# A change to a kernel

A Trainium2 kernel in raw Bass. Each change is traced through the code before it is run; then its result is given, and at the end why.

## The inputs

From the reference program:

~~~python
D_MODEL = 1024
BATCH = 1
SEQ = 1024
DEPTH = 2
DEC_BATCH = 8
DEC_SEQ = 16
PAST_LEN = 1024
CHUNK = 64
N_EVEN = (DEPTH + 1) // 2
N_ODD = DEPTH // 2
EPS = 1e-6
CONV_W = 4
NEG_INF = -1e30
LRU_WIDTH = D_MODEL // 2
LRU_HEADS = 8
LRU_BLOCK = LRU_WIDTH // LRU_HEADS
LRU_C = 8.0
HEAD_DIM = 64
ATT_HEADS = (D_MODEL // 2) // HEAD_DIM
ATT_KV_HEADS = 2
ATT_GROUP = ATT_HEADS // ATT_KV_HEADS
WINDOW = 128
ROT_DIM = HEAD_DIM // 4
ROPE_THETA = 500000.0
ATT_WIDTH = ATT_HEADS * HEAD_DIM
KV_WIDTH = ATT_KV_HEADS * HEAD_DIM
EVEN_IN = 2 * LRU_WIDTH + ATT_WIDTH + 2 * KV_WIDTH + ATT_WIDTH
EVEN_MIX = LRU_WIDTH + ATT_WIDTH
EVEN_SPLITS = (LRU_WIDTH, 2 * LRU_WIDTH, 2 * LRU_WIDTH + ATT_WIDTH,
               2 * LRU_WIDTH + ATT_WIDTH + KV_WIDTH, 2 * LRU_WIDTH + ATT_WIDTH + 2 * KV_WIDTH)
GDN_DK = 128
GDN_DV = 128
GDN_HEADS = D_MODEL // GDN_DV
GDN_KW = GDN_HEADS * GDN_DK
GDN_VW = GDN_HEADS * GDN_DV
GDN_CONV_CH = 2 * GDN_KW + GDN_VW
~~~

The reference program's inputs, by name, type and shape:

~~~text
x_prompt: float32 [1, 1024, 1024]
x_sample: float32 [8, 16, 1024]
state_lru_conv: float32 [1, 8, 3, 512]
state_lru_h: float32 [1, 8, 512]
cache_swa_k: float32 [1, 8, 128, 2, 64]
cache_swa_v: float32 [1, 8, 128, 2, 64]
state_gdn_conv: float32 [1, 8, 3, 3072]
state_gdn_s: float32 [1, 8, 8, 128, 128]
c_prompt: float32 [1, 1024]
c_sample: float32 [8, 1024]
ev_mod_w: float32 [1, 1024, 3072]
ev_mod_b: float32 [1, 3072]
ev_norm_pre: float32 [1, 1024]
ev_norm_post: float32 [1, 1024]
ev_w_in: float32 [1, 1024, 2304]
lru_conv_w: float32 [1, 4, 512]
lru_conv_b: float32 [1, 512]
lru_w_a: float32 [1, 8, 64, 64]
lru_b_a: float32 [1, 512]
lru_w_x: float32 [1, 8, 64, 64]
lru_b_x: float32 [1, 512]
lru_lambda: float32 [1, 512]
swa_sinks: float32 [1, 8]
ev_w_out: float32 [1, 1024, 1024]
od_mod_w: float32 [1, 1024, 3072]
od_mod_b: float32 [1, 3072]
od_norm_pre: float32 [1, 1024]
od_norm_post: float32 [1, 1024]
od_w_in: float32 [1, 1024, 4112]
gdn_conv_w: float32 [1, 4, 3072]
gdn_a_log: float32 [1, 8]
gdn_dt_bias: float32 [1, 8]
gdn_head_norm: float32 [1, 128]
od_w_out: float32 [1, 1024, 1024]
~~~

## The kernel

This version passes the check below. Parts that the changes do not touch are left out, as marked.

~~~python
from contextlib import ExitStack
import numpy as np
import concourse.bass as bass
from concourse import mybir
F32 = mybir.dt.float32
ALU = mybir.AluOpType
ACT = mybir.ActivationFunctionType
AX = mybir.AxisListType
P = 128
D = 1024
KT = D // P
SEQ, NS, DS = 1024, 8, 16
NT = SEQ // P + 1
TOK = NT * P
# ... lines 15 to 17 left out
H = 8
HD = 64
TAPS = 4
PRE = TAPS - 1
# ... lines 22 to 24 left out
EPS = 1e-6
# ... lines 26 to 28 left out
def wait(eng, sem, value):
    eng.wait_ge(sem, value)
    if not isinstance(value, int):
        eng.sem_inc(PASSED[eng.engine], 1)
PASSED = {}
BA_GROUPS = 4
GROUPS, GB = 12, 9
# ... lines 36 to 43 left out
SLOTS = ([3, 3, 2, 3, 2, 3, 2, 3] + [3, 3] + [3, 3]
         + [2, 2] + [2, 2, 2] * 2 + [2, 2, 3] * 3 + [2, 2, 2] + [2, 2, 4]
         + [4, 4, 4])
TAIL = len(SLOTS) - 4
# ... lines 48 to 52 left out
def products(p):
    for i in range(*SPANS[p]):
        if i < UPPER:
            yield 0, GROUPS * 8 - UPPER + i
        else:
# ... lines 58 to 63 stand in the diff
class Count:
    def __init__(self, eng, sem):
        self.eng, self.sem, self.n, self.base = eng, sem, 0, 0
        self.last = sem, 0
    def mark(self, ins):
        self.n += 1
        self.last = self.sem, self.base + self.n
        return ins.then_inc(self.sem, 1)
    def tell(self, ins, sem, value):
        self.last = sem, value
        return ins.then_inc(sem, 1)
    def sync(self):
        wait(self.eng, *self.last)
# ... lines 77 to 88 left out
def nine(eng, count, body):
    c0 = count.n if count else 0
    body(0, 0, 0)
    per = count.n - c0 if count else 0
    body(1, 1, 0)
    body(2, 0, 1)
    with eng.Fori(1, 3) as i:
        if count:
            count.base = (i - 1) * (2 * per)
        body(i * 2 + 1, 1, i)
        body(i * 2 + 2, 0, i + 1)
    if count:
        count.base = 0
        count.n = c0 + 7 * per
    body(7, 1, 3)
    body(8, 0, 4)
def past(t, n):
    return not isinstance(t, int) or t >= n
# ... lines 107 to 111 left out
def encoder(nc, I, O):
    ctx = ExitStack()
    with ctx:
        sem_made = {}
        def sem(name):
            if name not in sem_made:
                sem_made[name] = ctx.enter_context(nc.semaphore(name))
            return sem_made[name]
        ARENA = 53200
        mem = ctx.enter_context(nc.sbuf_tensor("mem", [P, ARENA], F32))
        psum = ctx.enter_context(nc.psum_tensor("psum", [P, 8, 512], F32))
        at = [0]
        def take(*shape):
            n = int(np.prod(shape))
            ap = mem[:, at[0]:at[0] + n]
            at[0] += n
            assert at[0] <= ARENA, at[0]
            if len(shape) > 1:
                names = "abcd"[:len(shape)]
                ap = ap.rearrange(f"p ({' '.join(names)}) -> p {' '.join(names)}",
                                  **{k: s for k, s in zip(names[1:], shape[1:])})
            return ap
        HT = take(KT, TOK)
        YT = take(KT, TOK)
        ident = take(P)
        gate = take(2, D)
# ... lines 138 to 140 left out
        stat = take(16)
        halfneg = take(8)
        fixed_end = at[0]
        X = take(NT, D)
        x_end = at[0]
        def tok(ap, t):
            return ap[:, :, bass.ds(t * P, P)]
        wout_at = at[0]
        wout = take(KT, D)
        yst, xh = take(2, KT, P), take(2, D)
        oj, otmp = take(D), take(D)
# ... lines 152 to 157 left out
        at[0] = wout_at
# ... lines 159 to 176 left out
        at[0] = ring_at
# ... lines 178 to 190 left out
        mx, m2, nm, es, den, d2, rd = (take(8) for _ in range(7))
        att_end = at[0]
# ... lines 193 to 199 stand in the diff
        IDc, LMc = take(32), take(5, 32)
        RR, VN, QE, SP = take(P), take(P), take(P), take(P)
        RR8, VN8, QE8 = take(P), take(P), take(P)
        SQJ, halfpos = take(P), take(NT)
        assert at[0] <= wout_at
        at[0] = wout_at
        wr = take(4, KT, P)
        s1_at = at[0]
        S1 = take(3, TOK)
# ... lines 209 to 214 stand in the diff
        VM = take(2, P)
        KQS = take(2, P)
# ... lines 217 to 219 left out
        hc_at = at[0]
# ... lines 221 to 225 left out
        CB1 = take(3 * H, 1 + NS, PRE)
        assert at[0] <= ARENA
        OO = VB
        at[0] = s1_at
        Z, Z1, Z2, GR = take(2, TOK), take(2, TOK), take(2, TOK), take(3, TOK)
        wba = take(KT, 40)
# ... lines 232 to 245 stand in the diff
        block = ctx.enter_context(nc.Block())
        B = lambda b: psum[:, b, :]
        @block.sync
        def _(sp):
            PASSED[sp.engine] = sem("sp_passed")
            for ap, name in ((ident, "ident"), (cT, "cT"), (npre, "npre")):
                sp.dma_start(ap, I[name]).then_inc(sem("const_in"), 16)
            def mod_rows(l):
# ... lines 254 to 259 left out
                for g in range(4):
                    sp.dma_start(sel[32 * g:32 * g + 9], I["sel"]).then_inc(sem("modb_in"), 16)
                sp.dma_start(npost, I["npost"][l:l + 1, :].broadcast_to([P, D])
                             ).then_inc(sem("modb_in"), 16)
            def mod_loads(l, n):
                if n >= 2:
                    sp.wait_ge(sem("mod_mm"), 6 * l + n - 1)
                sp.dma_start(mw[l][:, n % 2], I["modw"][l, n]).then_inc(sem(f"mw_in{n % 2}"), 16)
            for q, (a, b) in enumerate(X_PIECES):
                sp.dma_start(X[:, a:b], I["x"][:, a:b]).then_inc(sem(f"x_in{q}"), 16)
# ... lines 270 to 323 left out
            sp.dma_start(wout[:, 0:wo_d], I["wout"][0, :, 0:wo_d]).then_inc(sem("wout_in"), 16)
# ... lines 325 to 327 left out
            sp.wait_ge(sem("out0"), 64)
            sp.wait_ge(sem("kout"), 32)
            sp.dma_start(wout[:, wo_d:], I["wout"][0, :, wo_d:]).then_inc(sem("wout_in"), 16)
# ... lines 331 to 333 left out
            sp.wait_ge(sem("x1_done"), NT)
# ... lines 335 to 350 left out
            for q in range(4):
                r = slice(32 * q, 32 * q + 32)
                sp.dma_start(LMc[r], I["lmask"][0:32, 0:5, 0:32]).then_inc(sem("l1_in"), 16)
                sp.dma_start(IDc[r], I["ident"][0:32, 0:32]).then_inc(sem("l1_in"), 16)
# ... lines 355 to 373 left out
            for i in range(3):
                sp.wait_ge(sem("pj_mm"), 3 * i + 3)
                weights(1, ORDER[i])
            def head(h, ahead):
                if not (isinstance(h, int) and h == 0):
# ... lines 379 to 384 stand in the diff
                    sp.wait_ge(sem("pj_mm"), 12 * h + 12)
                    weights(h + 1, 3)
                    sp.wait_ge(sem("eq_ready"), 3 * h + 3)
                    rows(h + 1)
                for i in range(3):
                    if ahead > 1:
                        sp.wait_ge(sem("pj_mm"), 12 * h + 3 * i + 15)
                        weights(h + 2, ORDER[i])
                    if i == 1:
                        sp.wait_ge(sem("sample_dve"), 6 * h + SAMPLE_DVE["state"])
                        sp.dma_start(O["ss"][bass.ds(h, 1)].rearrange("a p s v -> p (a s) v"), SS1
                                     ).then_inc(sem("ss_out"), 16)
                sp.wait_ge(sem("st_ready"), 8 * h + 8)
                sp.dma_start(O["sp"][bass.ds(h, 1)].rearrange("a p v -> p (a v)"), SP
# ... lines 399 to 426 stand in the diff
            sp.wait_ge(sem("ss_out"), 16 * H)
            sp.wait_ge(sem("out1"), 16)
        @block.gpsimd
        def _(pool):
            c = Count(pool, sem("pool_own"))
            PASSED[pool.engine] = sem("pool_passed")
            c.mark(pool.memset(halfneg, -0.5))
            c.sync()
            def norm(l, t, slot):
                T = l * NT + t
                st = lambda q: stat[:, 3 * slot + q:3 * slot + q + 1]
                wait(pool, sem("n_ss"), T + 1)
                c.mark(pool.tensor_scalar(st(1), st(0), 1.0 / D, EPS, ALU.mult, ALU.add))
                c.sync()
                pool.tensor_tensor(st(2), st(1), halfneg[:, 0:1], ALU.pow).then_inc(sem("n_rs"), 1)
# ... lines 442 to 454 left out
            def stage(t):
                if not (isinstance(t, int) and t == 0):
                    wait(pool, sem("qkv_mm"), t)
                pool.tensor_copy(hst, tok(HT, t)).then_inc(sem("hst_ready"), 1)
            def window(t):
# ... lines 460 to 463 left out
                pool.tensor_copy(kw, kT[:, bass.ds(t * P, 2 * P)]).then_inc(sem("kw_ready"), 1)
                if not (isinstance(t, int) and t == 0):
                    wait(pool, sem("pv_mm"), 4 * t)
                pool.tensor_copy(vw, V[:, bass.ds(t, 2)]).then_inc(sem("vw_ready"), 1)
# ... lines 468 to 470 left out
            wait(pool, sem("out0"), 32)
            c.mark(pool.memset(kT[:, 0:P], 0.0))
# ... lines 473 to 498 stand in the diff
            pool.memset(U1[:, :, 0:PRE], 0.0).then_inc(sem("u1_zero"), 1)
            def staged(h):
                wait(pool, sem("dve_step"), DVE_STEP["ca_ready"])
                c.tell(pool.tensor_copy(HCn, CA[:, :, :, bass.ds(h, 1)].rearrange("p q t a -> p q (t a)")),
                       sem("hcn_ready"), h + 1)
            def compact(h):
# ... lines 505 to 509 left out
                c.tell(i, sem("eec_ready"), h + 1)
                c.sync()
            def hist1(h, i):
# ... lines 513 to 515 left out
                pool.tensor_copy(CB1[:, bass.ds(h * 3 + m, 1), 0], U1[:, i:i + 1, SEQ:US]
                                 ).then_inc(sem("hist1"), 1)
# ... lines 518 to 520 left out
                ), sem("hist1"), 6 * h + 2 * i + 2)
# ... lines 522 to 571 left out
            def head(h, ahead=True):
                rest(h, ahead)
                scan(h, ahead)
                if ahead:
                    front(h + 1)
# ... lines 577 to 582 left out
            for i in range(3):
                hist1(0, i)
            compact(0)
            c.sync()
# ... lines 587 to 596 stand in the diff
            def mm(*a, **k):
                return pe.matmul(*a, **k)
            def tr(out, in_, n=P):
                return pe.transpose(out, in_, ident[0:n, 0:n])
            def mod_chunk(l, n, slot, turn, bank):
                pe.wait_ge(sem(f"mw_in{slot}"), 16 * (3 * l + 1) + 16 * turn)
# ... lines 603 to 664 left out
            def gates(m):
                first = isinstance(m, int) and m == 0
# ... lines 667 to 694 left out
            def att(t):
                first = isinstance(t, int) and t == 0
                sample = isinstance(t, int) and t == NT - 1
# ... lines 698 to 727 left out
                def turn(u):
# ... lines 729 to 753 left out
                for u in range(1, 4):
                    turn(u)
# ... lines 756 to 760 left out
            att(7)
# ... lines 762 to 779 stand in the diff
            pe.wait_ge(sem("out_ev"), NT)
# ... lines 781 to 793 left out
            def product(h, j):
# ... lines 795 to 797 left out
                if k == 0:
                    if n == 0:
                        pe.wait_ge(sem(f"w1_in{m}"), 16 * h + 16)
                    if g < 2:
                        if not (isinstance(h, int) and h == 0):
                            pe.wait_ge(sem("z_ev"), 3 * h + g - 1)
                    elif g < 11:
                        pe.wait_ge(sem("pj_ev"), 9 * h + g - 1)
                    else:
                        pe.wait_ge(sem("z_ev"), 3 * h + 1)
                x = mm(B(g % 2)[:, 0:NC], wr[:, m, k], HT[:, k, n * NC:(n + 1) * NC],
                       start=(k == 0), stop=(k == KT - 1))
                if k == KT - 1:
                    x.then_inc(sem("pj_mm"), 1)
# ... lines 812 to 814 left out
            def fill(h, p, ahead):
# ... lines 816 to 821 stand in the diff
                        a = col(m, k)[:, r]
                        x = mm(B(bank)[r, 32 * k:32 * k + 32], a, a, start=True, stop=True)
                return x
            def transposes(bank, m, ks, name, at=0):
                for i, k in enumerate(ks):
                    x = tr(at_(bank, at + i), col(m, k))
# ... lines 828 to 832 left out
            def gram_k(h):
                pe.wait_ge(sem("s1_ready"), 3 * h + 1)
                if not (isinstance(h, int) and h == 0):
                    pe.wait_ge(sem("sample_dve"), 6 * h)
                gram_tiles(5, 0).then_inc(sem("gc_mm"), 1)
            def gram_q(h):
                first = isinstance(h, int) and h == 0
                pe.wait_ge(sem("s1_ready"), 3 * h + 2)
# ... lines 841 to 847 stand in the diff
            def rest(h, ahead):
                first = isinstance(h, int) and h == 0
                lo, hi = range(4), range(4, 8)
                L = 6 * h
# ... lines 852 to 860 stand in the diff
                        pairs(4, 0, 1, (8,), "gq_mm", 2)
                    elif n == 2:
                        pairs(2, 0, 0, lo, "gram_mm")
                    elif n == 3:
# ... lines 865 to 879 left out
                for lv in range(1, 5):
                    n = NT if lv < 4 else NT - 1
                    wait(pe, sem("lv_ready"), 4 * h + lv)
                    if lv == 1:
                        wait(pe, sem("x0_ready"), h + 1)
                    else:
                        wait(pe, sem("n_ev1"), L + lv - 1)
# ... lines 887 to 938 left out
            def scan(h, ahead):
                for k in range(8):
# ... lines 941 to 946 left out
                            pe.wait_ge(sem("sample_dve"), 6 * h + SAMPLE_DVE["kqs"])
# ... lines 948 to 963 left out
                        pe.wait_ge(sem("sample_dve"), 6 * h + SAMPLE_DVE["r"])
                        mm(at_(4, 0), YF[:, 8], RR8, start=True, stop=True).then_inc(sem("sample_mm"), 1)
                    elif k == 3:
                        pe.wait_ge(sem("sample_dve"), 6 * h + SAMPLE_DVE["vn"])
# ... lines 968 to 971 left out
                    mm(at_(6, 2), KD[:, k], VN, start=True, stop=True).then_inc(sem("kv_mm"), 1)
# ... lines 973 to 976 left out
                    mm(at_(7, 1), EQ[:, k], VN, start=True, stop=True).then_inc(sem("o_mm"), 1)
                    if k == 4:
                        pe.wait_ge(sem("sample_dve"), 6 * h + SAMPLE_DVE["vm"])
                        pe.wait_ge(sem("sample_dve"), 6 * h + SAMPLE_DVE["o"])
# ... lines 981 to 984 left out
                    elif k == 6:
                        pe.wait_ge(sem("sample_dve"), 6 * h + SAMPLE_DVE["state"])
# ... lines 987 to 989 left out
            def outputs(h, n, ks, bank):
                pe.wait_ge(sem("on_ready"), 3 * h + n + 1)
                for i, k in enumerate(ks):
                    x = tr(at_(bank, i), OO[:, k])
                x.then_inc(sem("o_tp"), 1)
            def head(h, ahead=True):
                rest(h, ahead)
                scan(h, ahead)
# ... lines 998 to 1008 stand in the diff
            for q in range(3):
# ... lines 1010 to 1012 left out
            i.then_inc(sem("col_tr"), 1)
# ... lines 1014 to 1027 stand in the diff
            PASSED[act.engine] = sem("act_passed")
            wait(act, sem("const_in"), 48)
            act.activation(ctmp, cT, ACT.Tanh, scale=0.5).then_inc(sem("act_step"), 1)
            def square(l, t, slot):
                if l or past(t, 1):
                    wait(act, sem("n_ss"), l * NT + t)
                act.activation(oj, X[:, bass.ds(t, 1)].rearrange("p a d -> p (a d)"), ACT.Square,
                               accum_out=stat[:, 3 * slot:3 * slot + 1]).then_inc(sem("n_ss"), 1)
# ... lines 1036 to 1039 left out
            def scaled(l, t, slot):
# ... lines 1041 to 1043 left out
                act.activation(xh[:, slot], X[:, bass.ds(t, 1)].rearrange("p a d -> p (a d)"), ACT.Copy,
                               scale=stat[:, 3 * slot + 2:3 * slot + 3]).then_inc(sem("n_xh"), 1)
# ... lines 1046 to 1074 left out
            def lru(m):
                first = isinstance(m, int) and m == 0
# ... lines 1077 to 1105 left out
                    wait(act, sem("out0"), 32)
# ... lines 1107 to 1113 left out
            def att(t):
                first = isinstance(t, int) and t == 0
# ... lines 1116 to 1133 left out
                for u in range(4):
                    wait(act, sem("pt_tp"), 4 * t + u + 1)
                    if not first or u >= 2:
                        wait(act, sem("pv_mm"), 4 * t + u - 1)
                    act.activation(PT[:, u % 2].rearrange("p a t -> p (a t)"), B(6 + u % 2), ACT.Copy
                                   ).then_inc(sem("pt_ev"), 1)
            qkv_ev(0)
# ... lines 1141 to 1160 stand in the diff
            nine(act, None, lambda t, slot, turn: norm(1, t, slot))
            act.wait_ge(sem("ba_mm"), 1)
            act.wait_ge(sem("n_tp"), 2 * NT)
            for n in range(3):
                c.mark(act.activation(Z[0:H, 0, n * NC:(n + 1) * NC], B(5 + n)[0:H, 0:NC], ACT.Copy, scale=-1.0))
                c.mark(act.activation(Z[0:H, 1, n * NC:(n + 1) * NC], B(5 + n)[32:40, 0:NC], ACT.Copy))
# ... lines 1167 to 1176 left out
            def leave(h, g):
                first = isinstance(h, int) and h == 0
                m, n = divmod(g, 3)
                bk = B(g % 2)
                wait(act, sem("pj_mm"), 12 * h + g + 1)
                if m == 3:
                    if not first or n >= 2:
                        wait(act, sem("z_ev"), 3 * h + n - 1)
# ... lines 1185 to 1187 left out
                if not first and n == 0:
                    wait(act, sem("s1_ready"), 3 * h + m - 2)
# ... lines 1190 to 1198 left out
            def silu_tanh(h, m):
                wait(act, sem("cv_done"), 3 * h + m + 1)
                wait(act, sem("hist1"), 6 * h + 2 * m + 2)
# ... lines 1202 to 1206 left out
            def between(h, p, ahead):
                for dh, g in ended(p):
                    if ahead or not dh:
# ... lines 1210 to 1215 stand in the diff
                    n = NT if lv < 4 else NT - 1
                    wait(act, sem("w_mm"), L + lv)
                    act.activation(Wc[:, 0:n].rearrange("p c t -> p (c t)"), B(5)[:, 0:32 * n], ACT.Copy
                                   ).then_inc(sem("w_ev"), 1)
                    between(h, 2 * lv - 2, ahead)
                    if lv == 5:
# ... lines 1222 to 1233 left out
            def squares(h, k):
                if k < 8:
                    wait(act, sem("o_ready"), 8 * h + k + 1)
                else:
                    wait(act, sem("sample_dve"), 6 * h + SAMPLE_DVE["o"])
                x = act.activation(SQJ, OO[:, k], ACT.Square, accum_out=sso[:, k:k + 1])
                if k in (3, 7, 8):
                    c.tell(x, sem("sso"), 3 * h + {3: 1, 8: 2, 7: 3}[k])
                else:
                    c.mark(x)
            def scan(h, ahead):
                for k in range(8):
# ... lines 1246 to 1250 left out
                    if k == 2:
                        wait(act, sem("sample_dve"), 6 * h + SAMPLE_DVE["r"])
# ... lines 1253 to 1264 left out
                    if k == 5 and ahead:
                        exponent(h + 1)
# ... lines 1267 to 1275 stand in the diff
            act.wait_ge(sem("dve_step"), DVE_STEP["gl_ready"])
            act.activation(GL[0:H], GL[0:H], ACT.Exp).then_inc(sem("act_step"), 1)
# ... lines 1278 to 1287 left out
            for g in range(GB, GROUPS - 1):
                leave(0, g)
# ... lines 1290 to 1297 stand in the diff
            PASSED[dve.engine] = sem("dve_passed")
# ... lines 1299 to 1333 left out
            def norm(l, t, slot):
                sample = isinstance(t, int) and t == NT - 1
                dve.wait_ge(sem("n_tp"), l * NT + t + 1)
                src = [B(4 + 2 * slot + k // 4)[:, (k % 4) * P:(k % 4 + 1) * P] for k in range(KT)]
# ... lines 1338 to 1381 left out
            def lru(m):
                first = isinstance(m, int) and m == 0
# ... lines 1384 to 1442 left out
            def att(t):
                first = isinstance(t, int) and t == 0
                sample = isinstance(t, int) and t == NT - 1
# ... lines 1446 to 1487 left out
                else:
                    y = YT[:, 4:8, bass.ds(t * P, P)]
                    dve.scalar_tensor_tensor(y, B(3).rearrange("p (j u) -> p j u", j=4), 0.5, y,
                                             ALU.mult, ALU.mult).then_inc(sem("o_ev"), 1)
            rot(0)
# ... lines 1493 to 1513 stand in the diff
            dve.wait_ge(sem("kout"), 32)
            dve.wait_ge(sem("out0"), 64)
            mod_zero()
            dve.wait_ge(sem("modb_in"), 16 * 20)
            nine(dve, c, out0)
            dve.wait_ge(sem("x1_done"), NT)
# ... lines 1520 to 1579 left out
                                         ).then_inc(sem("z_ev"), 1)
            def silu(h, m):
                dve.wait_ge(sem("th1"), 3 * h + m + 1)
                T = U1[:, m, PRE:]
                dve.scalar_tensor_tensor(S1[:, m, 0:SEQ], T[:, 0:SEQ], 1.0, CV[:, m, 0:SEQ],
                                         ALU.add, ALU.mult)
                sm = lambda a: a.rearrange("p (s u) -> p s u", s=NS)[:, :, 0:DS]
                c.tell(dve.scalar_tensor_tensor(S1[:, m, SEQ:].rearrange("p (s u) -> p s u", s=NS),
                                                U1[:, m, US:].rearrange("p (s u) -> p s u", s=NS)[:, :, PRE:],
                                                1.0, sm(CV[:, m, US:]),
                                                ALU.add, ALU.mult), sem("s1_ready"), 3 * h + m + 1)
# ... lines 1591 to 1599 left out
            def between(h, p, ahead):
                for dh, g in ended(p):
                    if g >= GB and (ahead or not dh):
                        gated(h + dh, g - GB)
                for j in range(TAPS):
                    for dh, g in ended(p - 1 - j):
                        if g < GB and ahead:
                            conv(h + 1, g, j)
# ... lines 1608 to 1629 left out
            def keys(h, n):
                a, b, src = ((0, 4, four(2)), (8, 9, four(4, 0, 1)), (4, 8, four(3)))[n]
                dve.wait_ge(sem("tk"), 3 * h + n + 1)
                if n == 0:
                    c.sync()
                dve.tensor_tensor(KD[:, a:b], src, bc(kdc[:, a:b], 2, P), ALU.mult
                                  ).then_inc(sem("kd_ready"), 1)
            def norm_q(h):
                dve.wait_ge(sem("qc_mm"), h + 1)
                c.mark(dve.tensor_tensor(DG, B(6)[:, 0:32 * NT].rearrange("p (c t) -> p c t", t=32),
                                         bc(IDc, 1, NT), ALU.mult))
                c.sync()
                c.mark(dve.tensor_reduce(ssq, DG, AX.X, ALU.add))
                c.sync()
                c.tell(dve.tensor_scalar(f1, ssq, P * EPS, 4 * P * EPS * EPS, ALU.mult, ALU.add),
                       sem("ssq_ready"), h + 1)
            def values(h, n):
                a, b, src = ((8, 9, four(4, 1, 1)), (0, 4, four(4)), (4, 8, four(2)))[n]
# ... lines 1648 to 1653 left out
            def queries(h, n):
                a, b, src = ((8, 9, four(4, 2, 1)), (0, 4, four(3)), (4, 8, four(4)))[n]
# ... lines 1656 to 1658 left out
                dve.tensor_tensor(EQ[:, a:b], src, EE[:, a:b], ALU.mult).then_inc(sem("eq_ready"), 1)
# ... lines 1660 to 1663 left out
            def rest(h, ahead):
                L = 6 * h
# ... lines 1666 to 1672 stand in the diff
                    elif lv == 3:
# ... lines 1674 to 1676 left out
                    between(h, 2 * lv - 2, ahead)
                    if lv == 2:
                        upper(h, 0)
                    elif lv == 3:
                        values(h, 1)
                    elif lv == 4:
                        queries(h, 1)
                    dve.wait_ge(sem("n_mm"), L + lv)
                    dve.wait_ge(sem("x0_ready" if lv == 1 else "n_ev1"), h + 1 if lv == 1 else L + lv - 1)
# ... lines 1686 to 1691 stand in the diff
                dve.wait_ge(sem("n_mm"), L + 5)
                dve.tensor_scalar(XW[32:64, :, 0:32], B(6)[32:64, 0:256].rearrange("p (c t) -> p c t", t=32),
                                  -1.0, None, ALU.mult).then_inc(sem("n_ev1"), 1)
                between(h, 9, ahead)
                between(h, 10, ahead)
# ... lines 1697 to 1705 left out
            def outputs(h, n, a, b, bank):
                dve.wait_ge(sem("o_tp"), 3 * h + n + 1)
                if n == 0:
                    dve.wait_ge(sem("z_ev"), 3 * h + 3)
                y = YT[:, bass.ds(h, 1), a * P:b * P].rearrange("p a t -> p (a t)")
                dve.scalar_tensor_tensor(y, B(bank)[:, 0:(b - a) * P], HN, y, ALU.mult, ALU.mult
                                         ).then_inc(sem("y1_done"), 1)
            def scan(h, ahead):
                for k in range(8):
# ... lines 1715 to 1723 left out
                                                     ALU.mult, ALU.add).then_inc(sem("sample_dve"), 1)
# ... lines 1725 to 1731 left out
                                        ).then_inc(sem("sample_dve"), 1)
                    elif k == 2:
                        dve.wait_ge(sem("sample_mm"), 5 * h + SAMPLE_MM["tr"])
                        dve.tensor_copy(VN8, at_(4, 0)).then_inc(sem("sample_dve"), 1)
                        dve.wait_ge(sem("sample_dve"), 6 * h + SAMPLE_DVE["vn"])
                        dve.tensor_tensor(VM, bc(VN8, 1, 2), bc(M2, 2, P), ALU.mult
                                          ).then_inc(sem("sample_dve"), 1)
# ... lines 1739 to 1755 left out
                    if k == 3:
                        dve.wait_ge(sem("sample_mm"), 5 * h + SAMPLE_MM["o"])
                        dve.tensor_tensor(OO[:, 8], QE8, at_(4, 1), ALU.add).then_inc(sem("sample_dve"), 1)
                    elif k == 5:
# ... lines 1760 to 1762 left out
                        dve.tensor_tensor(ss, ss, psum[:, 2:6, 0:256], ALU.add).then_inc(sem("sample_dve"), 1)
                        dve.wait_ge(sem("o_ready"), 8 * h + 4)
# ... lines 1765 to 1772 stand in the diff
                    if k == 6:
                        outputs(h, 0, 0, 4, 2)
                        outputs(h, 1, 8, 9, 4)
            def head(h, ahead=True):
                rest(h, ahead)
                scan(h, ahead)
                if ahead:
                    front(h + 1)
# ... lines 1781 to 1794 stand in the diff
                    for j in range(TAPS):
# ... lines 1796 to 1800 left out
            for m in range(2):
                silu(0, m)
# ... lines 1803 to 1816 stand in the diff
    return np.ascontiguousarray(v.reshape(-1, P).T)
# ... lines 1818 to 1847 left out
    for lv in range(7):
# ... lines 1849 to 1913 left out
def _read_out(r):
# ... lines 1915 to 1917 left out
    cb1 = r["cb1"].reshape(P, H, 3, 1 + NS, PRE).transpose(3, 4, 2, 1, 0).reshape(1 + NS, PRE, 3 * D)
# ... lines 1919 to 1927 left out
def kernel(**inputs):
# ... lines 1929 to 1932 left out
    ins = {k: nc.dram_tensor(k, v.shape, F32, kind="ExternalInput").ap() for k, v in arrays.items()}
# ... lines 1934 to 1937 left out
~~~

## The check

Each version is built for the chip and then run in the instruction-level simulator with its race detector on. The run must end, and the outputs must be finite and agree with the reference within bounds. A version can fail by a data race, a semaphore race, a deadlock, NaN or inf, wrong values, a read of memory that it has not written, or a refusal by the build. The simulator fills memory that was never written with NaN and refuses most reads of bytes that still belong to an earlier tile. The race detector takes semaphore waits and drains, with what follows from them, as order. Queue order serves between TensorE's matmuls and transposes, except in the row-tile case below; on another engine it does not order a compute instruction's write after an earlier compute instruction's read, whatever the distance. It also counts as data races, when nothing orders them, two engines on one PSUM bank and 32-partition quadrant, reads included; two matmuls from different row tiles of one tiling mode into one bank and quadrant; and two Pool instructions in which different Q7 cores both read or both write the same 16 partitions, the cores being counted from each operand's start partition. A wait on an engine's compute instruction covers its earlier compute instructions. Most reads of SBUF or PSUM bytes last written under another tensor's name are refused, padding included.

## Change 1, to the kernel above

~~~diff
--- before.py
+++ after.py
@@ -58,6 +58,14 @@
             yield 1, i - UPPER
 def ended(p):
     return [(dh, j // 8) for dh, j in products(p) if j % 8 == 7] if p >= 0 else []
+EARLY = (0, 1, 2, 3, 8)
+LATE = (4, 5, 6, 7)
+FIRST = 3
+def shares(p):
+    if p >= FIRST:
+        for i in range(2 * (p - FIRST), 2 * (p - FIRST) + 2):
+            yield divmod(i, KT - 1)
+assert 2 * (len(SLOTS) - FIRST) == 2 * len(EARLY) * (KT - 1)
 SLOT_OF = {g: p for p in range(len(SLOTS)) for dh, g in ended(p) if dh}
 TANH = {SLOT_OF[2] + TAPS + 1: 0, SLOT_OF[5] + TAPS + 1: 1, len(SLOTS) - 1: 2}
 assert SLOT_OF[8] + TAPS <= len(SLOTS) - 1
@@ -193,7 +201,7 @@
         at[0] = fixed_end
         U1 = take(3, UW)
         CV = take(3, UW)
-        assert at[0] >= fixed_end + 6 * D
+        zt_at = at[0]
         zt = take(2, NC)
         HN, M8, M2 = take(1), take(NS), take(2)
         ssk, ssq, kk, r2, vs, kdc, f1, f2, fo, sso = (take(NT) for _ in range(10))
@@ -209,6 +217,7 @@
         ee_at = at[0]
         EE = take(NT, P)
         UM = take(NT - 1, P)
+        kd_at = at[0]
         KD, VB, EQ, YF = take(NT, P), take(NT, P), take(NT, P), take(NT, P)
         XW = take(NT - 1, 64)
         SS1 = take(NS, P)
@@ -232,14 +241,17 @@
         reset = take(TOK)
         nega, dtb, GL = take(1), take(1), take(16)
         assert at[0] <= hc_at
+        at[0] = wout_at
+        wout1a = take(3, D)
         at[0] = fixed_end
-        wout1a = take(6, D)
+        wout1b, oj1 = take(5, D), take(D)
+        assert at[0] <= zt_at
+        at[0] = wout_at + 3 * D
+        otmp1 = take(D)
         at[0] = ee_at
-        wout1b = take(2, D)
-        at[0] = wout_at
-        yst1, oj1, otmp1 = take(2, KT, P), take(D), take(D)
-        at[0] = s1_at
         XT = take(2, D)
+        assert at[0] <= kd_at
+        PART = HT.rearrange("p k t -> p (k t)").rearrange("p (t d) -> p t d", d=D)
         x1_dram = nc.dram_tensor("x1_dram", (P, NT, D), F32, kind="Internal").ap()
         row_dram = nc.dram_tensor("row_dram", (H, TOK), F32, kind="Internal").ap()
         eg_dram = nc.dram_tensor("eg_dram", (H, 16), F32, kind="Internal").ap()
@@ -379,6 +391,13 @@
                     sp.wait_ge(sem("ss_out"), 16 * h)
                 sp.dma_start(SS1, I["gs"][bass.ds(h, 1)].rearrange("a p s v -> p (a s) v")
                              ).then_inc(sem("ss_in"), 16)
+                if not ahead:
+                    sp.wait_ge(sem("pj_mm"), 12 * H - 3)
+                    sp.dma_start(wout1a, I["wout"][1, :, 0:3]).then_inc(sem("wout1_in"), 16)
+                    sp.wait_ge(sem("s1_ready"), 3 * H)
+                    sp.dma_start(wout1b, I["wout"][1, :, 3:8]).then_inc(sem("wout1_in"), 16)
+                    sp.wait_ge(sem("hist1"), 6 * H)
+                    sp.dma_start(O["cb1"], CB1).then_inc(sem("out1"), 16)
                 if ahead:
                     sp.wait_ge(sem("s1_ready"), 3 * h + 3)
                     history(h + 1)
@@ -399,28 +418,19 @@
                              ).then_inc(sem("sp_out"), 16)
             tiles(sp, None, H - 2, lambda h: head(h, 2))
             head(H - 2, 1)
-            sp.wait_ge(sem("hist1"), 6 * H)
-            sp.dma_start(O["cb1"], CB1).then_inc(sem("out1"), 16)
-            sp.wait_ge(sem("s1_ready"), 3 * H)
-            sp.dma_start(wout1a, I["wout"][1, :, 0:6]).then_inc(sem("wout1_in"), 16)
+            def residual(i):
+                if i >= 2:
+                    sp.wait_ge(sem(f"y_out{i % 2}"), 16 * (i // 2))
+                sp.dma_start(XT[:, i % 2], x1_dram[:, (EARLY + LATE)[i]]).then_inc(sem(f"xt_in{i % 2}"), 16)
+            head(H - 1, 0)
             sp.wait_ge(sem("eq_ready"), 3 * H)
             sp.wait_ge(sem("w_ev"), 6 * H)
-            sp.dma_start(wout1b, I["wout"][1, :, 6:8]).then_inc(sem("wout1_in"), 16)
-            head(H - 1, 0)
-            sp.wait_ge(sem("y1_done"), 3 * H)
-            def residual(t, slot, turn):
-                if not (isinstance(turn, int) and turn == 0):
-                    wait(sp, sem(f"y_out{slot}"), 16 * turn)
-                sp.dma_start(XT[:, slot], x1_dram[:, bass.ds(t, 1)].rearrange("p a d -> p (a d)")
-                             ).then_inc(sem(f"xt_in{slot}"), 16)
-            def last(t, slot, turn):
-                if not (isinstance(t, int) and t == NT - 1):
-                    residual(t + 1, 1 - slot, turn + slot)
-                wait(sp, sem("x1_done"), NT + t + 1)
-                sp.dma_start(O["y"][:, bass.ds(t, 1)].rearrange("p a d -> p (a d)"), XT[:, slot]
-                             ).then_inc(sem(f"y_out{slot}"), 16)
-            residual(0, 0, 0)
-            nine(sp, None, last)
+            residual(0)
+            for i, t in enumerate(EARLY + LATE):
+                if i < NT - 1:
+                    residual(i + 1)
+                sp.wait_ge(sem("x1_done"), NT + i + 1)
+                sp.dma_start(O["y"][:, t], XT[:, i % 2]).then_inc(sem(f"y_out{i % 2}"), 16)
             sp.wait_ge(sem("y_out0"), 16 * 5)
             sp.wait_ge(sem("y_out1"), 16 * 4)
             sp.wait_ge(sem("sp_out"), 16 * H)
@@ -473,26 +483,28 @@
             c.mark(pool.memset(V[:, 0], 0.0))
             c.sync()
             tiles(pool, None, NT - 1, window)
-            def stationary(l, t, slot, stage_to):
-                if l or past(t, 2):
-                    wait(pool, sem("out_mm"), l * NT + t - 1)
-                pool.tensor_copy(stage_to[:, slot], tok(YT, t)).then_inc(sem("yst_ready"), 1)
-            def out(l, t, slot, stage_to):
+            def stationary(t, slot):
+                if past(t, 2):
+                    wait(pool, sem("out_mm"), t - 1)
+                pool.tensor_copy(yst[:, slot], tok(YT, t)).then_inc(sem("yst_ready"), 1)
+            def out_stats(T, slot):
+                st = lambda q: stat[:, 6 + 5 * slot + q:7 + 5 * slot + q]
+                wait(pool, sem("o_ss"), T + 1)
+                c.mark(pool.tensor_tensor(st(2), st(0), st(1), ALU.add))
+                c.sync()
+                c.mark(pool.tensor_scalar(st(3), st(2), 1.0 / D, EPS, ALU.mult, ALU.add))
+                c.sync()
+                pool.tensor_tensor(st(4), st(3), halfneg[:, 0:1], ALU.pow).then_inc(sem("o_rs"), 1)
+            def out(t, slot):
                 if not (isinstance(t, int) and t == NT - 1):
-                    stationary(l, t + 1, 1 - slot, stage_to)
-                st = lambda q: stat[:, 6 + 5 * slot + q:7 + 5 * slot + q]
-                wait(pool, sem("o_ss"), l * NT + t + 1)
-                c.mark(pool.tensor_tensor(st(2), st(0), st(1), ALU.add))
-                c.sync()
-                c.mark(pool.tensor_scalar(st(3), st(2), 1.0 / D, EPS, ALU.mult, ALU.add))
-                c.sync()
-                pool.tensor_tensor(st(4), st(3), halfneg[:, 0:1], ALU.pow).then_inc(sem("o_rs"), 1)
+                    stationary(t + 1, 1 - slot)
+                out_stats(t, slot)
             wait(pool, sem("o_ev"), NT)
             wait(pool, sem("rope_done"), NT)
             wait(pool, sem("kout"), 32)
             wait(pool, sem("out0"), 64)
-            stationary(0, 0, 0, yst)
-            nine(pool, c, lambda t, slot, turn: out(0, t, slot, yst))
+            stationary(0, 0)
+            nine(pool, c, lambda t, slot, turn: out(t, slot))
             nine(pool, c, lambda t, slot, turn: norm(1, t, slot))
             wait(pool, sem("n_tp"), 2 * NT)
             wait(pool, sem("x1_out"), 16)
@@ -587,10 +599,8 @@
             front(0)
             tiles(pool, c, H - 1, head)
             head(H - 1, False)
-            wait(pool, sem("y1_done"), 3 * H)
-            wait(pool, sem("z_ev"), 3 * H)
-            stationary(1, 0, 0, yst1)
-            nine(pool, c, lambda t, slot, turn: out(1, t, slot, yst1))
+            for i in range(NT):
+                out_stats(NT + i, i % 2)
         @block.tensor
         def _(pe):
             PASSED[pe.engine] = sem("pe_passed")
@@ -762,18 +772,17 @@
             att(8)
             pe.wait_ge(sem("o_ev"), NT)
             pe.wait_ge(sem("wout_in"), 32)
-            def out(l, t, slot, st, w):
-                T = l * NT + t
-                pe.wait_ge(sem("yst_ready"), T + 1)
-                if past(T, 2):
-                    pe.wait_ge(sem("out_ev"), T - 1)
+            def out(t, slot):
+                pe.wait_ge(sem("yst_ready"), t + 1)
+                if past(t, 2):
+                    pe.wait_ge(sem("out_ev"), t - 1)
                 for n in range(2):
                     for k in range(KT):
-                        i = mm(B(2 * slot + n), st[:, slot, k], w(k)[:, n * 512:(n + 1) * 512],
+                        i = mm(B(2 * slot + n), yst[:, slot, k], wout[:, k, n * 512:(n + 1) * 512],
                                start=(k == 0), stop=(k == KT - 1))
                 i.then_inc(sem("out_mm"), 1)
             def out0(t, slot, turn):
-                out(0, t, slot, yst, lambda k: wout[:, k])
+                out(t, slot)
                 if not (isinstance(t, int) and t in (0, 7, 8)):
                     mod_chunk(1, t - 1, 1 - slot, turn + slot - 1, 5 - slot)
             nine(pe, None, out0)
@@ -816,6 +825,37 @@
                 for dh, j in products(p):
                     if ahead or not dh:
                         product(h + dh, j)
+                if not ahead:
+                    for u, k in shares(p):
+                        share(u, k)
+            w1out = lambda k: wout1a[:, k] if k < 3 else wout1b[:, k - 3]
+            def share(u, k):
+                t, n = EARLY[u // 2], u % 2
+                if k == 0:
+                    if u == 0:
+                        pe.wait_ge(sem("y1_done"), 3 * H - 3)
+                        pe.wait_ge(sem("z_ev"), 3 * H)
+                        pe.wait_ge(sem("wout1_in"), 32)
+                    elif u >= 2:
+                        pe.wait_ge(sem("part_ev"), u - 1)
+                x = mm(B(n), YT[:, k, t * P:(t + 1) * P], w1out(k)[:, n * 512:(n + 1) * 512],
+                       start=(k == 0), stop=(k == KT - 2))
+                if k == KT - 2:
+                    x.then_inc(sem("part_mm"), 1)
+            def out1(i, t, ks):
+                if i == 0:
+                    pe.wait_ge(sem("part_ev"), 2 * len(EARLY))
+                elif i == 1:
+                    pe.wait_ge(sem("sample_dve"), 6 * H)
+                else:
+                    pe.wait_ge(sem("out_ev"), NT + i - 1)
+                for n in range(2):
+                    for k in ks:
+                        if k == KT - 1:
+                            pe.wait_ge(sem("y1_done"), 3 * H - 1 if t in EARLY else 3 * H)
+                        x = mm(B(4 * (i % 2) + n), YT[:, k, t * P:(t + 1) * P],
+                               w1out(k)[:, n * 512:(n + 1) * 512], start=(k == ks[0]), stop=(k == ks[-1]))
+                x.then_inc(sem("out_mm"), 1)
             def gram_tiles(bank, m):
                 for k in range(NT):
                     for r in strips:
@@ -841,7 +881,8 @@
                 if not first:
                     pe.wait_ge(sem("st_ready"), 8 * h)
                 gram_tiles(6, 1).then_inc(sem("qc_mm"), 1)
-                if not first:
+            def turn_k(h):
+                if not (isinstance(h, int) and h == 0):
                     pe.wait_ge(sem("y1_done"), 3 * h - 1)
                 transposes(2, 0, range(4), "tk")
                 transposes(4, 0, (8,), "tk")
@@ -852,9 +893,11 @@
                 def extra(n):
                     if n == 0:
                         if not first:
-                            pe.wait_ge(sem("y1_done"), 3 * h)
+                            outputs(h - 1, 2, range(4, 8), 3)
+                    elif n == 1:
+                        if not first:
+                            wait(pe, sem("y1_done"), 3 * h)
                         transposes(3, 0, hi, "tk")
-                    elif n == 1:
                         pe.wait_ge(sem("s1_ready"), 3 * h + 3)
                         pe.wait_ge(sem("kd_ready"), 3 * h + 2)
                         transposes(4, 2, (8,), "tv", 1)
@@ -998,11 +1041,18 @@
                 if ahead:
                     gram_k(h + 1)
                     fill(h, TAIL + 1, ahead)
+                    turn_k(h + 1)
+                    fill(h, TAIL + 2, ahead)
                     gram_q(h + 1)
-                    fill(h, TAIL + 2, ahead)
-                outputs(h, 2, range(4, 8), 3)
-                if ahead:
                     fill(h, TAIL + 3, ahead)
+                else:
+                    for p in (1, 2, 3):
+                        fill(h, TAIL + p, ahead)
+                    outputs(h, 2, range(4, 8), 3)
+                    for i, t in enumerate(EARLY):
+                        out1(i, t, (KT - 1,))
+                    for i, t in enumerate(LATE):
+                        out1(len(EARLY) + i, t, range(KT))
             for j in range(BA_GROUPS * KT):
                 product(0, j)
             pe.wait_ge(sem("act_step"), ACT_STEP["rows_ready"])
@@ -1014,14 +1064,10 @@
             for j in range(BA_GROUPS * KT, GROUPS * KT - UPPER):
                 product(0, j)
             gram_k(0)
+            turn_k(0)
             gram_q(0)
             tiles(pe, None, H - 1, head)
             head(H - 1, False)
-            pe.wait_ge(sem("y1_done"), 3 * H)
-            pe.wait_ge(sem("z_ev"), 3 * H)
-            pe.wait_ge(sem("wout1_in"), 32)
-            nine(pe, None, lambda t, slot, turn: out(1, t, slot, yst1,
-                                                       lambda k: wout1a[:, k] if k < 6 else wout1b[:, k - 6]))
         @block.scalar
         def _(act):
             c = Count(act, sem("act_own"))
@@ -1141,20 +1187,21 @@
             tiles(act, c, 7, att)
             att(7)
             att(8)
-            def out(l, t, slot, junk):
-                T = l * NT + t
+            def out(T, slot, src, junk):
                 for n in range(2):
                     if n == 0:
-                        wait(act, sem("out_mm"), T + 1)
                         if past(T, 1):
                             wait(act, sem("o_ss"), T)
                     st = 6 + 5 * slot + n
-                    i = act.activation(junk[:, n * 512:(n + 1) * 512], B(2 * slot + n), ACT.Square,
+                    i = act.activation(junk[:, n * 512:(n + 1) * 512], src(n), ACT.Square,
                                        accum_out=stat[:, st:st + 1])
                     if n == 0:
                         c.mark(i)
                 i.then_inc(sem("o_ss"), 1)
-            nine(act, c, lambda t, slot, turn: out(0, t, slot, oj))
+            def out0(t, slot):
+                wait(act, sem("out_mm"), t + 1)
+                out(t, slot, lambda n: B(2 * slot + n), oj)
+            nine(act, c, lambda t, slot, turn: out0(t, slot))
             wait(act, sem("x1_done"), NT)
             wait(act, sem("o_ss"), NT)
             square(1, 0, 0)
@@ -1210,6 +1257,12 @@
                         leave(h + dh, g)
                 if ahead and p in TANH:
                     silu_tanh(h + 1, TANH[p])
+                if not ahead:
+                    for u, k in shares(p):
+                        if k == KT - 2:
+                            wait(act, sem("part_mm"), u + 1)
+                            act.activation(PART[:, EARLY[u // 2], (u % 2) * 512:(u % 2 + 1) * 512], B(u % 2),
+                                           ACT.Copy).then_inc(sem("part_ev"), 1)
             def rest(h, ahead):
                 L = 6 * h
                 for lv in range(1, 6):
@@ -1267,9 +1320,8 @@
             def head(h, ahead=True):
                 rest(h, ahead)
                 scan(h, ahead)
-                if ahead:
-                    for p in (1, 2, 3):
-                        between(h, TAIL + p, ahead)
+                for p in (1, 2, 3):
+                    between(h, TAIL + p, ahead)
             at_ = lambda bk, i: B(bk)[:, i * P:(i + 1) * P]
             for g in range(BA_GROUPS):
                 leave(0, g)
@@ -1290,8 +1342,14 @@
             silu_tanh(0, 2)
             tiles(act, c, H - 1, head)
             head(H - 1, False)
-            wait(act, sem("pj_mm"), GROUPS * H)
-            nine(act, c, lambda t, slot, turn: out(1, t, slot, oj1))
+            for i, t in enumerate(EARLY + LATE):
+                if t in EARLY:
+                    wait(act, sem("out_ev"), NT + i + 1)
+                    out(NT + i, i % 2, lambda n: PART[:, t, n * 512:(n + 1) * 512], oj1)
+                else:
+                    wait(act, sem("x1_done"), NT + i - 1)
+                    wait(act, sem("out_mm"), NT + i + 1)
+                    out(NT + i, i % 2, lambda n: B(4 * (i % 2) + n), oj1)
         @block.vector
         def _(dve):
             c = Count(dve, sem("dve_own"))
@@ -1493,21 +1551,25 @@
             tiles(dve, c, 7, att)
             att(7)
             att(8)
-            def out(l, t, slot, x, tmp):
-                T = l * NT + t
-                w = 1 if isinstance(t, int) and t == NT - 1 else 0
+            def out(T, slot, sample, src, x, tmp, evicts=True):
+                w = 1 if sample else 0
                 if past(T, 1):
                     dve.wait_ge(sem("x1_done"), T)
                 dve.wait_ge(sem("o_rs"), T + 1)
                 rs = stat[:, 10 + 5 * slot:11 + 5 * slot]
-                c.mark(dve.scalar_tensor_tensor(tmp[:, 0:512], B(2 * slot), rs, gate[:, w, 0:512],
+                c.mark(dve.scalar_tensor_tensor(tmp[:, 0:512], src(0), rs, gate[:, w, 0:512],
                                                 ALU.mult, ALU.mult))
-                dve.scalar_tensor_tensor(tmp[:, 512:], B(2 * slot + 1), rs, gate[:, w, 512:],
-                                         ALU.mult, ALU.mult).then_inc(sem("out_ev"), 1)
-                dve.wait_ge(sem("out_ev"), T + 1)
+                i = dve.scalar_tensor_tensor(tmp[:, 512:], src(1), rs, gate[:, w, 512:], ALU.mult, ALU.mult)
+                if evicts:
+                    c.tell(i, sem("out_ev"), T + 1)
+                else:
+                    c.mark(i)
+                c.sync()
                 dve.tensor_tensor(x, x, tmp, ALU.add).then_inc(sem("x1_done"), 1)
             def out0(t, slot, turn):
-                out(0, t, slot, X[:, bass.ds(t, 1)].rearrange("p a d -> p (a d)"), otmp)
+                sample = isinstance(t, int) and t == NT - 1
+                out(t, slot, sample, lambda n: B(2 * slot + n),
+                    X[:, bass.ds(t, 1)].rearrange("p a d -> p (a d)"), otmp)
                 if not (isinstance(t, int) and t in (0, 7, 8)):
                     mod_chunk(1, t - 1, 5 - slot)
             dve.wait_ge(sem("o_ev"), NT)
@@ -1666,7 +1728,9 @@
                 for lv in range(1, 5):
                     n = NT if lv < 4 else NT - 1
                     if lv == 1:
-                        keys(h, 2)
+                        norm_q(h)
+                        if not (isinstance(h, int) and h == 0):
+                            outputs(h - 1, 2, 4, 8, 3)
                     elif lv == 2:
                         values(h, 0)
                         queries(h, 0)
@@ -1686,6 +1750,8 @@
                     dve.tensor_tensor(XY[:, :, 0:n], XY[:, :, 0:n],
                                       psum[:, 6:8, 0:32 * n].rearrange("p a (c t) -> p a c t", t=32),
                                       ALU.subtract).then_inc(sem("n_ev1"), 1)
+                    if lv == 1:
+                        keys(h, 2)
                     between(h, 2 * lv - 1, ahead)
                 queries(h, 2)
                 between(h, 8, ahead)
@@ -1765,8 +1831,6 @@
                         normed(h, 0, 0, 4)
                         dve.wait_ge(sem("sample_dve"), 6 * h + SAMPLE_DVE["o"])
                         normed(h, 1, 8, 9)
-                    elif k == 7 and ahead:
-                        silu(h + 1, 1)
                     if ahead and k in (3, 4, 5):
                         exponents(h + 1, 3 * (k - 3), 3 * (k - 2))
                     between(h, 13 + 3 * k, ahead)
@@ -1781,14 +1845,12 @@
                     between(h, TAIL + 1, ahead)
                     keys(h + 1, 0)
                     keys(h + 1, 1)
+                    silu(h + 1, 1)
                     between(h, TAIL + 2, ahead)
                 dve.wait_ge(sem("o_ready"), 8 * h + 8)
                 normed(h, 2, 4, 8)
                 if ahead:
-                    norm_q(h + 1)
                     between(h, TAIL + 3, ahead)
-                outputs(h, 2, 4, 8, 3)
-                if ahead:
                     silu(h + 1, 2)
             for g in range(GROUPS - 1):
                 if g < GB:
@@ -1803,14 +1865,26 @@
             front(0)
             keys(0, 0)
             keys(0, 1)
-            norm_q(0)
             silu(0, 2)
             tiles(dve, c, H - 1, head)
             head(H - 1, False)
-            def last(t, slot, turn):
-                dve.wait_ge(sem(f"xt_in{slot}"), 16 * turn + 16)
-                out(1, t, slot, XT[:, slot], otmp1)
-            nine(dve, c, last)
+            def partial(i):
+                t = EARLY[i]
+                dve.wait_ge(sem("out_mm"), NT + i + 1)
+                if i == 0:
+                    dve.wait_ge(sem("part_ev"), 2 * len(EARLY))
+                p = PART[:, t].rearrange("p (a d) -> p a d", a=2)
+                b = psum[:, 4 * (i % 2):4 * (i % 2) + 2]
+                dve.tensor_tensor(p, p, b, ALU.add).then_inc(sem("out_ev"), 1)
+            outputs(H - 1, 2, 4, 8, 3)
+            partial(0)
+            for i, t in enumerate(EARLY + LATE):
+                if i + 1 < len(EARLY):
+                    partial(i + 1)
+                dve.wait_ge(sem(f"xt_in{i % 2}"), 16 * (i // 2) + 16)
+                early = t in EARLY
+                src = (lambda n: PART[:, t, n * 512:(n + 1) * 512]) if early else (lambda n: B(4 * (i % 2) + n))
+                out(NT + i, i % 2, t == NT - 1, src, XT[:, i % 2], otmp1, not early)
 def _rows(w):
     return np.ascontiguousarray(w.reshape(KT, P, -1).transpose(1, 0, 2))
 def _cols(v):
~~~

### Trace

1. Hunks in order.
 - Constants `EARLY`, `LATE`, `FIRST`, `shares`.
 - Arena: `wout1a` (3·D) over `wr`, `wout1b` (5·D) and `oj1` over U1/CV, `otmp1` over `wr[3]`, XT over EE/UM, PART over HT.
 - SP: wout1 and cb1 DMAs move into `head(H-1, 0)`; residual loop unrolled in EARLY+LATE order.
 - Pool: layer-1 staging removed, `out_stats` kept.
 - PE: `share` (banks 0/1), `out1` (banks 0/1, 4/5), `turn_k` split from `gram_q`, `outputs(h-1,2)` moved into `extra(0)`.
 - ACT: evicts shares to PART, squares PART or PSUM.
 - DVE: `norm_q`, `outputs(.,2)`, `keys(h,2)` and `silu(h+1,1)` move; `partial` and a new final loop.

2. Slot arithmetic. SLOTS has 8+2+2+2+6+9+3+3+3 = 38 entries. The assertion gives 2·35 = 70 = 2·5·7. `shares(3)` is (0,0),(0,1); slot 6 gives (0,6),(1,0); slot 37 gives (9,5),(9,6). k runs 0 to 6 and `stop=(k == KT - 2)` falls on 6. TAIL = 34, and the ACT and DVE scans call `between(h, 13 + 3 * k)` up to 34, then TAIL+1 to 3. The new `else` in PE and the ungated ACT loop run slots 35 to 37. PE's fills inside rest and scan are left out.

3. Arena. `wr` is 4·1024 floats, so `wout1a` is exactly `wr[0..2]` and `otmp1` is `wr[3]`. Does the wout1a DMA hit live weights? `pj_mm >= 12*H-3` = 93 means groups 0 to 8 of head 7 are finished, and those are m = 0, 1, 2. otmp1 is first written after DVE waits `out_mm`, which follows every product on PE. XT is 2048 floats inside EE+UM = 1152+1024 = 2176; its assertion holds.

4. Does `wout1b` overwrite U1 before Pool's `hist1` reads it, given that the `hist1` wait comes afterwards on SP? `silu_tanh` waits `hist1 >= 6*h + 2*m + 2`, `silu` waits `th1`, and the DMA waits `s1_ready` 24. For h=7, m=2 the history count is 48, so the chain covers it, and it also covers the last CV read. oj1 is first written after `out_ev` 10, later on DVE still.

5. First share. It waits `y1_done` 21, `z_ev` 24 and `wout1_in` 32. The 21st y1_done is DVE's `outputs(6, 2)` at lv 1 of head 7, whose transposes PE issues in `extra(0)`. `z_ev` 24 needs group 11. PE primes up to `GROUPS*KT-UPPER`, while ACT and DVE prime ten groups plus g=10, so UPPER lies in one group; the first three slots hold 3+3+2 = 8 products. Group 11 therefore ends by slot 2 if UPPER is 8. DVE evicts it in `between(h, 2)` before its wait for `n_mm` L+2. Nothing printed makes that depend on PE's slot 3. `wout1_in` depends on `s1_ready` 24, which DVE gives at the end of head 6. No cycle appears.

6. Share recycling. Unit u uses bank u%2 and waits `part_ev >= u-1`, so unit 2 waits for unit 0's eviction and unit 9 for unit 7's. ACT waits `part_mm` u+1. The accumulation group is alone in its bank. The Trainium skill on PSUM says `first_mm` clears only that bank × quadrants, so interleaved work in banks 2 to 7 leaves it intact. PART lies over HT: `part_mm` 1 follows every product on PE, so HT has no reader left. HT is 8·1152 = 9216 = 9·1024 floats, so the view is exact.

7. `out1`. i=0: `part_ev` 10 frees banks 0/1, and `y1_done` 23 covers head 7's tokens 0 to 3 and tile 8. i=1: `sample_dve` 48 covers the state read of banks 2 to 5, and the same y1_done 23 covers bank 4's `outputs(h,1)`. i=2 waits `out_ev` 10, from partial(0). i=5 waits 13, from partial(3), which read banks 4/5. i=6 waits 14, from partial(4). i=7 waits 15, the eviction of i=5, whose `c.tell` value is T+1 = 15. Each count matches. i=5's wait on y1_done 24 is fed by `outputs(H-1, 2, ...)`, which DVE issues before partial(0).

8. Statistics. Could ACT overwrite `stat` cells of slot 0 at i=2 while Pool or DVE still uses those of i=0? ACT waits `out_ev` 12, which is partial(2). DVE runs partial(0), partial(1), out(0), partial(2), and out(0) waited `o_rs`. So Pool's reads precede. Pool writes st(4) for i=2 only after that same point. At i=5 ACT waits `x1_done` 13, which is out(3), the same slot. DVE's read of a bank in `out` follows `o_rs`, hence ACT's Square of that bank; no ACT/DVE collision in banks 0/1 or 4/5.

9. DVE operands. `partial` adds SBUF p and PSUM `[P,2,512]`, one PSUM input, as the skill's PSUM page allows. `out` with `evicts=False` marks and `c.sync()`s before the add; with `evicts=True` it syncs on out_ev. XT loads: `xt_in` values 16·(i//2)+16; SP's `residual(2)` waits `y_out0` 16, issued at i=0. Totals 5 and 4 fit the final waits. The lambdas over i and t are called inside their own iteration.

10. Moved head work. `turn_k(h+1)` waits `y1_done` 3h+2, from `outputs(h,0)` and `outputs(h,1)` at k == 6. DVE's order keys(0), keys(1), silu(1) meets PE's order turn_k, gram_q. `gram_q` needs s1_ready 3(h+1)+2, given by that silu; `tk` comes beforehand. No cycle.

11. OO is VB. Does a value write of head h destroy OO[:,4:8] of head h−1 before its transposes? DVE issues `outputs(h-1, 2)`, which waits `o_tp`, before `values`. In bank 3, `extra(1)` waits y1_done 3h before writing tk. `keys(h, 2)` now follows the lv-1 subtraction, which PE needs for lv 2, so keys waiting on `extra(1)` cannot block it.

12. Bank 6: `norm_q(h)` now reads it in `rest`. Can PE's lv-1 product write bank 6 first? PE waits `lv_ready` 4h+1 and `x0_ready` h+1 there; their producers are left out, as is the position of `extra(1)`, whose y1_done wait would cover it for h>0. DVE itself waits `n_mm` only after norm_q. In the code before, head 0's norm_q had no y1_done cover either, which suggests a chain through `ssq_ready`, though it is not visible. This stays open.

13. Weighing. All new counts, banks and aliases followed above close. The riskiest new accesses are PART over HT, closed by `part_ev`/`part_mm` after `z_ev` 3·H, and norm_q's bank-6 read, which step 12 leaves open; if unordered it would be a data race. Forecast: the version passes, with a data race as the main alternative.

Verdict before the run: it passes the check (chance of passing: 66 in 100).

### Result

The version passed the check. It also gave the right result on a Trainium2 chip.

## Why change 1 passed

A near version failed with a data race:

~~~text
RaceCondition: Single-core race (core 0)
WRITE(mem) without proper synchronization with prior op READ(mem) which is Pool instruction #400, but this WRITE is only synchronized with Pool instructions through #399.
Prior Instruction I-1070 :  PL TensorTensor wait:S[o_ss]>=13 out=[dt.float32@mem_set+21037:[[53200, 128], [1, 1]]] in=[dt.float32@mem_set+21035:[[53200, 128], [1, 1]], dt.float32@mem_set+21036:[[53200, 128], [1, 1]]] op=AluOpType.add  update:S[pool_own]++1
[cut]
~~~

From that version to this one:

~~~diff
--- before.py
+++ after.py
@@ -1348,4 +1348,5 @@
                     out(NT + i, i % 2, lambda n: PART[:, t, n * 512:(n + 1) * 512], oj1)
                 else:
+                    wait(act, sem("x1_done"), NT + i - 1)
                     wait(act, sem("out_mm"), NT + i + 1)
                     out(NT + i, i % 2, lambda n: B(4 * (i % 2) + n), oj1)
~~~

The fragile place is reuse of the `stat` cells by the final loop's squares. Slot 1 serves i=3 and i=5. ACT's Square at i=5 writes st(0) and st(1) anew; Pool's `ALU.add` for i=3 reads them after `o_ss` 13.

In the unchanged loop the chain was closed: ACT waited `out_mm` T+1, PE had waited `out_ev` T-1, and DVE issued that eviction after `o_rs` T-1. Now early tiles raise `out_ev` from `partial`, ahead of the statistics. For early i, `partial(i)` still follows `out(NT + i - 2, ...)`, so ACT's wait on `out_ev` suffices.

At i=5 that fails: PE's wait is `out_ev` 13, from `partial(3)`. The strongest order ACT holds is its i=4 wait, `out_ev` 14, from `partial(4)`. That follows the output of i=2, hence Pool through i=2's `pow`. This fits the message: synchronized through #399, racing with #400, the `o_ss` 13 add. The printed part of the message does not name the writer. The one added line orders only ACT's late squares, and the first of them on slot 1 after i=3 is the Square at i=5.

`wait(act, sem("x1_done"), NT + i - 1)` asks for 13 there, the output of i=3, which waited `o_rs` 13. The deciding rule, from the check as stated and the message, is that a write needs semaphore order after an earlier read on another engine.

The trace in hindsight. The forecast was right. Step 8 decided it: it named the `stat` slot reuse, took i=2 through `partial(2)` and `out(0)`, and closed i=5 with `x1_done` 13 as out(3). The near version's race is exactly what that wait removes. Step 13 ranked other accesses as riskiest and left this one out of its weighing. Step 5 rested on an unseen `UPPER`. Step 12 left bank 6 in `norm_q` open; the pass shows that the detector found no race there.

To carry over. When an eviction semaphore is raised earlier than the statistics that it used to follow, check at the switch between the two tile kinds that the next writer of each small statistics slot still waits for the reader two tiles back.
